# A change to a kernel

A Trainium2 kernel in Tile for eight cores. Each change is traced through the code before it is run; then its result is given, and at the end why.

## The inputs

From the reference program:

~~~python
D_MODEL = 2048
BATCH = 1
SEQ = 512
DEPTH = 1
MIX_WIDTH = D_MODEL
CONV_CH = MIX_WIDTH // 2
CONV_GROUPS = 8
CONV_K = 31
GDN_HEAD_DIM = 128
GDN_V_HEADS = (MIX_WIDTH // 2) // GDN_HEAD_DIM
GDN_QK_HEADS = GDN_V_HEADS // 2
GDN_K_WIDTH = GDN_QK_HEADS * GDN_HEAD_DIM
GDN_V_WIDTH = GDN_V_HEADS * GDN_HEAD_DIM
SHORT_CONV_K = 4
CHUNK = 64
D_FF = ((8 * D_MODEL // 3 + 255) // 256) * 256
FFN_CONV_K = 3
EPS = 1e-6
IN_WIDTH = 2 * CONV_CH + 2 * GDN_K_WIDTH + 2 * GDN_V_WIDTH + 2 * GDN_V_HEADS
kernel_name = "hymba_style_conformer_conv_gated_deltanet_convffn"
_drawn_inputs = setup_float32
def setup_float32(seed: int = 0) -> dict:
    key = jax.random.key(0)
    ks = jax.random.split(key, 24)
    L = DEPTH
    def nrm(k, shape, scale):
        return jax.random.normal(k, shape, jnp.float32) * scale
    dt = jnp.exp(jax.random.uniform(ks[10], (L, GDN_V_HEADS), jnp.float32,
                                    np.log(1e-3).astype(np.float32), np.log(1e-1).astype(np.float32)))
    return {
        "x": nrm(ks[0], (BATCH, SEQ, D_MODEL), 1.0),
        "mix_norm_g": 1.0 + nrm(ks[1], (L, D_MODEL), 0.02),
        "w_in": nrm(ks[2], (L, D_MODEL, IN_WIDTH), D_MODEL ** -0.5),
        "conv_dw_w": nrm(ks[3], (L, CONV_K, CONV_CH), CONV_K ** -0.5),
        "conv_dw_b": nrm(ks[4], (L, CONV_CH), 0.02),
        "conv_ln_g": 1.0 + nrm(ks[5], (L, CONV_CH), 0.02),
        "conv_ln_b": nrm(ks[6], (L, CONV_CH), 0.02),
        "conv_pw_w": nrm(ks[7], (L, CONV_CH, CONV_CH), CONV_CH ** -0.5),
        "conv_pw_b": nrm(ks[8], (L, CONV_CH), 0.02),
        "gdn_conv_w": nrm(ks[9], (L, SHORT_CONV_K, 2 * GDN_K_WIDTH + GDN_V_WIDTH), SHORT_CONV_K ** -0.5),
        "gdn_a_log": jnp.log(jax.random.uniform(ks[11], (L, GDN_V_HEADS), jnp.float32, 1.0, 16.0)),
        "gdn_dt_bias": dt + jnp.log(-jnp.expm1(-dt)),
        "gdn_norm_g": 1.0 + nrm(ks[12], (L, GDN_HEAD_DIM), 0.02),
        "w_out": nrm(ks[13], (L, MIX_WIDTH, D_MODEL), MIX_WIDTH ** -0.5),
        "ffn_norm_g": 1.0 + nrm(ks[14], (L, D_MODEL), 0.02),
        "w_up": nrm(ks[15], (L, D_MODEL, 2 * D_FF), D_MODEL ** -0.5),
        "ffn_conv_w": nrm(ks[16], (L, FFN_CONV_K, D_FF), FFN_CONV_K ** -0.5),
        "ffn_conv_b": nrm(ks[17], (L, D_FF), 0.02),
        "w_down": nrm(ks[18], (L, D_FF, D_MODEL), D_FF ** -0.5),
        "final_norm_g": 1.0 + nrm(ks[19], (D_MODEL,), 0.02),
    }
def setup_float32(seed=0):
    import zlib
    import numpy as np
    out = dict(_drawn_inputs(seed))
    spreads = {}
    factors = {'mix_norm_g': 3.407,
     'conv_dw_b': 19.443,
     'conv_ln_g': 44.416,
     'conv_ln_b': 52.816,
     'conv_pw_b': 35.264,
     'gdn_norm_g': 7.378,
     'ffn_norm_g': 11.71,
     'ffn_conv_b': 16.857,
     'final_norm_g': 8.491}
    for name, (base, spread) in spreads.items():
        noise = np.random.default_rng([zlib.crc32(name.encode()), seed]).standard_normal(out[name].shape)
        drawn = base * np.exp(spread * noise) if base else spread * noise
        out[name] = __import__('jax').numpy.asarray(drawn.astype(out[name].dtype))
    for name, factor in factors.items():
        out[name] = (out[name] * factor).astype(out[name].dtype)
    return out
def setup_inputs():
    return {k: jnp.asarray(v).astype(jnp.bfloat16) for k, v in setup_float32(0).items()}
~~~

## The kernel

This version passes the check below. Parts that the changes do not touch are left out, as marked.

~~~python
from concourse import mybir
import concourse.bass as bass
BF = mybir.dt.bfloat16
F32 = mybir.dt.float32
I32 = mybir.dt.int32
ALU = mybir.AluOpType
ACTF = mybir.ActivationFunctionType
GRP = [list(range(8))]
EPS = 1e-6
AX8 = ("core_a", "core_b", "hbm")
def input_shard_spec():
    return {
        "ffn_norm_g": (None, AX8),
        "conv_dw_w": (None, None, AX8),
        "conv_dw_b": (None, AX8),
        "conv_ln_g": (None, AX8),
        "conv_ln_b": (None, AX8),
        "conv_pw_w": (None, None, AX8),
        "conv_pw_b": (None, AX8),
        "w_out": (None, None, AX8),
        "ffn_conv_w": (None, None, AX8),
        "ffn_conv_b": (None, AX8),
        "w_down": (None, AX8, None),
    }
def kernel(tc, ins, outs):
    nc = tc.nc
    out = outs[0]
    PE, DVE, ACT, POOL, SP = nc.tensor, nc.vector, nc.scalar, nc.gpsimd, nc.sync
    with tc.sbuf_pool(name="keep", bufs=1) as kp, tc.psum_pool(name="ps", bufs=1) as pp:
        mix_cm = tc.sbuf_pool(name="mix", bufs=1)
        mp = mix_cm.__enter__()
        def T(shape, dt=BF, name=None, pool=None, tag=None, bufs=None):
            kw = {}
            if tag is not None:
                kw["tag"] = tag
            if bufs is not None:
                kw["bufs"] = bufs
            return (pool or mp).tile(shape, dt, name=name, **kw)
        def PS(shape, dt=F32, name=None, tag="ps", bufs=4):
            return pp.tile(shape, dt, name=name, tag=tag, bufs=bufs)
        def sync_dep(inst, on, why):
            tc.add_manual_dep(inst.ins, on.ins.name, mybir.DependencyInfo(mybir.DependencyClass.Sync, mybir.DependencyReason.DATA),
                              reason=why)
# ... lines 44 to 59 left out
        def xs(t, c):
            return x2[c // 2][:, t, c % 2, :]
        def ld_w(dst, off, rows=slice(0, 2048)):
            return SP.dma_start(out=dst, in_=win[rows, off].rearrange("(k p) c -> p k c", p=128))
        def rsqrt(dst, src, scale):
            n = dst.shape[0]
            ACT.activation(dst, src, ACTF.Ln, scale=scale, bias=epst[0:n])
            ACT.activation(dst, dst, ACTF.Exp, scale=-0.5)
        xg = T([128, 16, 512], name="xg")
        ss = T([128, 4, 4], F32, name="ss")
        with tc.manual_schedule():
# ... lines 71 to 129 left out
            tmpm = T([128, 4, 128], name="tmpm", tag="A1")
            def lm(ls):
                for l in ls:
                    DVE.tensor_scalar(tmpm[:, l % 4, :], yl[:], float(1 << l), -1.0, ALU.is_ge, ALU.mult)
                for l in ls:
                    DVE.scalar_tensor_tensor(lmask[:, l, :], yl[:], float(2 << l), tmpm[:, l % 4, :], ALU.is_lt, ALU.mult)
# ... lines 136 to 148 left out
            def row_rstd():
                DVE.tensor_reduce(sst[:], ss[:], mybir.AxisListType.X, ALU.add)
                rsqrt(rst[:], sst[:], 1.0 / 2048)
                for c in range(4):
                    DVE.tensor_scalar(dgt[:, c, :], identf[:], rst[:, c:c + 1], None, ALU.mult)
            def row_bcast():
                for c in range(4):
                    PE.matmul(psr[:, c * 128:(c + 1) * 128], onesf[:], dgt[:, c, :], start=True, stop=True)
# ... lines 157 to 159 left out
            for c in range(4):
# ... lines 161 to 184 left out
                if c == 1:
# ... lines 186 to 189 left out
                    for i in range(4):
                        DVE.tensor_scalar(dgs[:, i, :], identb[:], prmA[:, i:i + 1], None, ALU.mult)
                if c == 2:
                    pstc = PS([128, 31], BF, name="pstc")
                    PE.transpose(pstc[:], prmc[:], identb[0:31, 0:31])
                    prmC = T([128, 31], F32, name="prmC")
                    ACT.copy(prmC[:], pstc[:])
            row_bcast()
            for i in range(4, 8):
                DVE.tensor_scalar(dgs[:, i, :], identb[:], prmA[:, i:i + 1], None, ALU.mult)
            dgw = T([128, 31, 128], name="dgw", tag="x0")
            for i in range(31):
                POOL.tensor_scalar(dgw[:, i, :], cmat[:], prmC[:, i:i + 1], None, ALU.mult)
        wvz = T([128, 16, 2, 128], name="wvz", tag="w2")
        ld_w(wvz[:, :, 0, :], bass.ds(pid * 128 + 3072, 128))
        ld_w(wvz[:, :, 1, :], bass.ds(pid * 128 + 4096, 128))
        wpw = T([128, 8, 128], name="wpw")
        SP.dma_start(out=wpw[:], in_=ins["conv_pw_w"][0].rearrange("(k p) c -> p k c", p=128))
        xr = T([128, 4, 256], name="xr")
        SP.dma_start(out=xr[:], in_=ins["x"][0, :, bass.ds(pid * 256, 256)].rearrange("(t p) c -> p t c", p=128))
        wo = T([128, 16, 256], name="wo", tag="w1")
        chain = [SP.dma_start(out=wo[:, 8 * i:8 * i + 8], in_=ins["w_out"][0, 1024 * i:1024 * i + 1024, :].rearrange(
            "(k p) c -> p k c", p=128)) for i in range(2)]
        POOL.memset(prm3[:], 0.0)
        SP.dma_start(out=prm3[0:2, :], in_=ins["ffn_norm_g"][0].rearrange("(r c) -> r c", c=128))
        for w in range(3):
            SP.dma_start(out=prm3[2 + 5 * w:7 + 5 * w, :],
                         in_=ins["ffn_conv_w"][0, w, 0:640].rearrange("(r c) -> r c", c=128))
        SP.dma_start(out=prm3[17:22, :], in_=ins["ffn_conv_b"][0, 0:640].rearrange("(r c) -> r c", c=128))
        SP.dma_start(out=prm3[22:25, 0:64], in_=ins["ffn_conv_w"][0, :, 640:704])
        SP.dma_start(out=prm3[25:26, 0:64], in_=ins["ffn_conv_b"][:, 640:704])
        g8 = T([8, 256], name="g8")
        SP.dma_start(out=g8[:], in_=ins["final_norm_g"][:].rearrange("(q f) -> q f", q=8))
        wup = T([128, 16, 2, 704], name="wup", pool=kp)
        wupt = T([128, 16, 2, 64], name="wupt", pool=kp)
        for k in range(0, 16, 2):
            rows = slice(k * 128, (k + 2) * 128)
            for s in range(2):
                d = SP.dma_start(out=wup[:, k:k + 2, s, :],
                                 in_=ins["w_up"][0, rows, bass.ds(pid * 704 + 5632 * s, 704)].rearrange(
                                     "(k p) c -> p k c", p=128))
                sync_dep(d, chain[-2], "few loads in flight, so that exchanges do not queue behind them")
                chain.append(d)
        ENG = {mybir.EngineType.PE, mybir.EngineType.Activation, mybir.EngineType.DVE}
        man = tc.manual_schedule(engines=ENG)
        man.__enter__()
        def clampy(src, nm, n=512):
            y = T([128, n], name=f"y{nm}", tag="YC", bufs=2)
            DVE.tensor_scalar(y[:], src, -43.0, None, ALU.max)
            return y
        def sig1(y, nm, n=512):
            e = T([128, n], F32, name=f"e{nm}", tag="f32", bufs=5)
            ACT.activation(e[:], y[:], ACTF.Exp, scale=-1.0)
            return e
        def sig2(e):
            ACT.activation(e[:], e[:], ACTF.Ln, bias=1.0)
        def sig3(e, nm, n=512):
            g = T([128, n], name=f"g{nm}", tag="SG", bufs=2)
            ACT.activation(g[:], e[:], ACTF.Exp, scale=-1.0)
            return g
        def sigm(y, nm, n=512):
            e = sig1(y, nm, n)
            sig2(e)
            return sig3(e, nm, n)
        def scaled(psrc, nm):
            buf = T([128, 515], name=f"cb{nm}")
            DVE.memset(buf[:, 0:3], 0.0)
            DVE.tensor_tensor(buf[:, 3:515], psrc[:], rsb[:], ALU.mult)
            return buf
        def short_conv(buf, d0, nm, t0=0, n=512):
            pc = PS([128, n], name=f"pc{nm}")
            for j in range(4):
                PE.matmul(pc[:], dgs[:, d0 + j, :], buf[:, t0 + j:t0 + j + n], start=(j == 0), stop=(j == 3))
            return pc
        class Proj:
            def __init__(self, w, s, nm):
                self.w, self.s, self.nm, self.p = w, s, nm, None
            def go(self, k0, k1):
                if self.p is None:
                    self.p = PS([128, 512], name=f"pj{self.nm}", tag="acc", bufs=3)
                for k in range(k0, k1):
                    PE.matmul(self.p[:], self.w[:, k, self.s, :], xg[:, k, :], start=(k == 0), stop=(k == 15))
        pg, pa = Proj(wag, 1, "g"), Proj(wag, 0, "a")
        pv, pz = Proj(wvz, 0, "v"), Proj(wvz, 1, "z")
# ... lines 274 to 308 left out
        lnb = T([128, 4], F32, name="lnb")
# ... lines 310 to 314 left out
        pgr = PS([128, 4, 128], name="pgr", tag="acc", bufs=3)
# ... lines 316 to 318 left out
        gc = T([128, 4], F32, name="gc")
# ... lines 320 to 323 left out
        dif = T([128, 4, 128], F32, name="dif", tag="f32", bufs=5)
        for h in range(2):
# ... lines 326 to 333 left out
            pnk.append(t_)
            pg.go(10 + 3 * h, 13 + 3 * h)
            if h == 0:
                DVE.tensor_tensor(dif[:], pgr[:], gc[:].unsqueeze(2).to_broadcast([128, 4, 128]), ALU.subtract)
        lnb4 = lnb[:].unsqueeze(2).to_broadcast([128, 4, 128])
        dmx = T([128, 4, 128], F32, name="dmx", tag="f32", bufs=5)
        DVE.scalar_tensor_tensor(dmx[:], dif[:], 0.0, lnb4, ALU.max, ALU.subtract)
        for h in range(2):
            t_ = T([128, 256], F32, name=f"rk{h}", tag="f32", bufs=5)
            ACT.activation(t_[:], pnk[h][:], ACTF.Ln, bias=epst[:])
            rk.append(t_)
        for h in range(2):
            ACT.activation(rk[h][:], rk[h][:], ACTF.Exp, scale=-0.5)
        for h in range(2):
            DVE.scalar_tensor_tensor(kn[:, 2 * h:2 * h + 2, :].rearrange("p c f -> p (c f)"), sk[h][:], 1.0, rk[h][:], ALU.mult, ALU.mult)
        dB = T([128, 4, 128], name="dB")
        ACT.activation(dB[:], dmx[:], ACTF.Exp, scale=-1.0)
        pa.go(0, 2)
        pkk = PS([128, 4, 128], name="pkk")
        lb = T([128, 4, 128], name="lb")
        nl = T([128, 7, 4, 128], name="nl", tag="x1")
        idb2 = identb[:].unsqueeze(1).to_broadcast([128, 2, 128])
        ptt = PS([128, 4, 128], BF, name="ptt")
        tn = [T([128, 2, 128], name=f"tn0{h}", tag=f"tn{h}", bufs=2) for h in range(2)]
        tt = [T([128, 2, 128], name=f"tt0{h}", tag=f"tt{h}", bufs=2) for h in range(2)]
        def level_mask(l, h):
            cs = slice(2 * h, 2 * h + 2)
            DVE.tensor_tensor(nl[:, l, cs], lb[:, cs], lmask[:, l, :].unsqueeze(1).to_broadcast([128, 2, 128]), ALU.mult)
        for h in range(2):
            cs = slice(2 * h, 2 * h + 2)
            for c in (2 * h, 2 * h + 1):
                PE.matmul(pkk[:, c, :], kn[:, c, :], kn[:, c, :], start=True, stop=True)
            pa.go(2 + 2 * h, 4 + 2 * h)
            DVE.tensor_tensor(lb[:, cs], pkk[:, cs], dB[:, cs], ALU.mult)
            level_mask(0, h)
            DVE.tensor_tensor(tn[h][:], nl[:, 0, cs], idb2, ALU.add)
        for h in range(2):
            cs = slice(2 * h, 2 * h + 2)
            for c in range(2):
                PE.transpose(ptt[:, 2 * h + c, :], tn[h][:, c, :], identb[:])
            pa.go(6 + 2 * h, 8 + 2 * h)
            ACT.copy(tt[h][:], ptt[:, cs])
            level_mask(1, h)
        lm((4, 5, 6))
        for i in range(8, 12):
            DVE.tensor_scalar(dgs[:, i, :], identb[:], prmA[:, i:i + 1], None, ALU.mult)
        ag = T([128, 512], name="ag", tag="A2")
        DVE.tensor_tensor(ag[:], pg.p[:], rsb[:], ALU.mult)
        eag = sig1(clampy(ag[:], "a"), "a")
        fac = T([128, 4, 4], F32, name="fac")
        DVE.tensor_copy(fac[:, 0, :], lnb[:])
        DVE.tensor_tensor(fac[:, 1, :], lnb[:], gc[:], ALU.add)
        DVE.tensor_copy(fac[:, 3, :], pgr[:, :, 127])
        DVE.tensor_tensor(fac[:, 2, :], fac[:, 3, :], gc[:], ALU.subtract)
        fill = []
        def later(fn, cost=0.0):
            fill.append((cost, fn))
        def F(us):
            while fill and us > 0:
                cost, fn = fill.pop(0)
                fn()
                us -= cost
            while fill and fill[0][0] == 0.0:
                fill.pop(0)[1]()
        def mm(pj, k0, k1):
            for k in range(k0, k1):
                later(lambda k=k: pj.go(k, k + 1), 0.263)
        V = {}
        def conv_in():
            sig2(eag)
            th = sig3(eag, "a")
            av = T([128, 512], name="av", tag="A1")
            DVE.tensor_tensor(av[:], pa.p[:], rsb[:], ALU.mult)
            ub = T([128, 542], name="ub")
            DVE.memset(ub[:, 0:30], 0.0)
            DVE.tensor_tensor(ub[:, 30:542], th[:], av[:], ALU.mult)
            V["ub"] = ub
        def gate_factors():
            ef = T([128, 4, 4], F32, name="ef")
            ACT.activation(ef[:], fac[:], ACTF.Exp)
            eg = T([128, 4, 128], name="eg")
            ACT.activation(eg[:], pgr[:], ACTF.Exp)
            dmn = T([128, 4, 128], F32, name="dmn", tag="f32", bufs=5)
            DVE.tensor_scalar(dmn[:], dif[:], 0.0, None, ALU.min)
            dT = T([128, 4, 128], name="dT")
            ACT.activation(dT[:], dmn[:], ACTF.Exp)
            DVE.tensor_tensor(dT[:], dT[:], minc[:].unsqueeze(1).to_broadcast([128, 4, 128]), ALU.mult)
            V.update(ef=ef, eg=eg, dT=dT)
        prm = T([128, 5], F32, name="prm")
        cb = T([128, 1], F32, name="cb")
        def col(i):
            return prm[:, i:i + 1]
        def conv_par():
            pstb = PS([128, 5], BF, name="pstb")
            PE.transpose(pstb[:], prmb[:], identb[0:5, 0:5])
            DVE.tensor_copy(prm[:], pstb[:])
            dwb = T([128, 1], name="dwb")
            DVE.tensor_copy(dwb[:], pstb[:, 0:1])
            V["dwb"] = dwb
        def conv_par2():
            dwb = V["dwb"]
            pcb = PS([128, 1], name="pcb")
            PE.matmul(pcb[:], cmat[:], dwb[:], start=True, stop=True)
            DVE.tensor_copy(cb[:], pcb[:])
        pus = {}
        def conv_mm(h, j):
            if j == 0:
                pus[h] = PS([128, 256], name=f"pu{h}", tag="acc", bufs=3)
            PE.matmul(pus[h][:], dgw[:, j, :], V["ub"][:, j + 256 * h:j + 256 * h + 256], start=(j == 0), stop=(j == 30))
        def gather(dst, src, stream, pat="R p f -> S p R f"):
            with tc.collective(replica_groups=GRP, shared_outs=[dst], sems=1, stream=stream) as cc:
                inc = cc.remote_dma_broadcast_einops(dst, src, remote_sem=cc.sems[0], repeat=pat)
                cc.wait_inc(cc.sems[0], inc, acquire=[dst])
        uall = T([128, 8, 512], name="uall", tag="w0")
        aall = T([128, 8, 512], name="aall", tag="x0")
        oall = T([128, 8, 512], name="oall", tag="x1")
        def tail(h):
            W = {}
            def s1():
                W["sq"] = T([128, 256], name=f"sqc{h}", tag="SQ", bufs=2)
                ACT.activation(W["sq"][:], pus[h][:], ACTF.Square, bias=cb[:])
            def s2():
                pvr = PS([128, 256], name=f"pvr{h}")
                PE.matmul(pvr[:], onesm[:], W["sq"][:], start=True, stop=True)
                W["rl"] = T([128, 256], F32, name=f"rl{h}", tag="f32", bufs=5)
                rsqrt(W["rl"][:], pvr[:], 1.0)
            def s3():
                un = T([128, 256], F32, name=f"un{h}", tag="f32", bufs=5)
                DVE.scalar_tensor_tensor(un[:], pus[h][:], cb[:], W["rl"][:], ALU.add, ALU.mult)
                DVE.tensor_scalar(un[:], un[:], col(1), col(2), ALU.mult, ALU.add)
                W["un"] = un
                W["y"] = clampy(un[:], f"u{h}", 256)
            def s4():
                W["g"] = sigm(W["y"], f"u{h}", 256)
            def s5():
                um = T([128, 256], name=f"umine{h}")
                DVE.tensor_tensor(um[:], W["un"][:], W["g"][:], ALU.mult)
                gather(uall[:, :, h * 256:(h + 1) * 256], um[:], f"u{h}")
            return s1, s2, s3, s4, s5
        def pointwise(h):
            tk = slice(h * 256, (h + 1) * 256)
            pp_ = PS([128, 256], name=f"pp{h}", tag="acc", bufs=3)
            for k in range(8):
                PE.matmul(pp_[:], wpw[:, k, :], uall[:, k, tk], start=(k == 0), stop=(k == 7))
            am = T([128, 256], name=f"amine{h}")
            ACT.activation(am[:], pp_[:], ACTF.Identity, bias=col(3))
            gather(aall[:, :, tk], am[:], f"a{h}")
        def kt():
            pkt = PS([128, 4, 128], BF, name="pkt")
            for c in range(4):
                PE.transpose(pkt[:, c, :], kn[:, c, :], identb[:])
            kT = T([128, 4, 128], name="kT", tag="YC", bufs=2)
            ACT.copy(kT[:], pkt[:])
            V["kbg"] = T([128, 4, 128], name="kbg")
            V["kd"] = T([128, 4, 128], name="kd")
            for c in range(4):
                DVE.tensor_scalar(V["kbg"][:, c, :], kT[:, c, :], V["ef"][:, 1, c:c + 1], None, ALU.mult)
            for c in range(4):
                DVE.tensor_scalar(V["kd"][:, c, :], kT[:, c, :], V["ef"][:, 2, c:c + 1], None, ALU.mult)
        def v1():
            V["vb0"] = scaled(pv.p, "v")
        def v2():
            V["pcv"] = short_conv(V["vb0"], 8, "v")
            V["yv"] = clampy(V["pcv"][:], "v")
        def v3():
            g = sigm(V["yv"], "v")
            V["vs"] = T([128, 512], name="sv")
            DVE.tensor_tensor(V["vs"][:], V["pcv"][:], g[:], ALU.mult)
        def v4():
            pvt = PS([128, 4, 128], BF, name="pvt")
            for c in range(4):
                PE.transpose(pvt[:, c, :], V["vs"][:, c * 128:(c + 1) * 128], identb[:])
            V["vb"] = T([128, 4, 128], name="vb")
            for c in range(4):
                DVE.tensor_scalar(V["vb"][:, c, :], pvt[:, c, :], V["ef"][:, 0, c:c + 1], None, ALU.mult)
        def q2():
            V["pcq"] = short_conv(qb, 4, "q")
            V["yq"] = clampy(V["pcq"][:], "q")
        def q3():
            g = sigm(V["yq"], "q")
            V["qs"] = T([128, 512], name="sq")
            DVE.tensor_tensor(V["qs"][:], V["pcq"][:], g[:], ALU.mult)
            V["sqq"] = T([128, 512], name="sqq", tag="SQ", bufs=2)
            DVE.tensor_tensor(V["sqq"][:], V["qs"][:], V["qs"][:], ALU.mult)
        def q4():
            pn = PS([128, 512], name="pnq")
            PE.matmul(pn[:], onesb[:, 0:128], V["sqq"][:], start=True, stop=True)
            r = T([128, 512], F32, name="rq", tag="f32", bufs=5)
            rsqrt(r[:], pn[:], 1.0)
            V["qn"] = T([128, 4, 128], name="qn")
            DVE.scalar_tensor_tensor(V["qn"][:].rearrange("p c f -> p (c f)"), V["qs"][:], 128.0 ** -0.5, r[:], ALU.mult, ALU.mult)
        def q5():
            pqk = PS([128, 4, 128], name="pqk")
            for c in range(4):
                PE.matmul(pqk[:, c, :], kn[:, c, :], V["qn"][:, c, :], start=True, stop=True)
            V["qk"] = T([128, 4, 128], name="qk")
            DVE.tensor_tensor(V["qk"][:], pqk[:], V["dT"][:], ALU.mult)
            V["qg"] = T([128, 4, 128], name="qg")
            DVE.tensor_tensor(V["qg"][:], V["qn"][:], V["eg"][:], ALU.mult)
        zs = T([128, 512], name="zs")
        def z1():
            V["zz"] = T([128, 512], name="zz", tag="A2")
            DVE.tensor_tensor(V["zz"][:], pz.p[:], rsb[:], ALU.mult)
            V["yz"] = clampy(V["zz"][:], "z")
        def z2():
            DVE.tensor_tensor(zs[:], V["zz"][:], sigm(V["yz"], "z")[:], ALU.mult)
        t0, t1 = tail(0), tail(1)
        def cm(h, j0, j1):
            for j in range(j0, j1):
                later(lambda j=j: conv_mm(h, j), 0.131)
        prf = T([128, 26], F32, name="prf", pool=kp)
        gfin = T([128, 256], name="gfin", pool=kp)
        bsum = T([128, 128], F32, name="bsum", pool=kp)
        def ffn_par():
            pst3 = PS([128, 26], BF, name="pst3")
            PE.transpose(pst3[:], prm3[:], identb[0:26, 0:26])
            DVE.tensor_copy(prf[:], pst3[:])
            selq = T([128, 128], name="selq")
            xm = T([128, 128], I32, name="xm")
            DVE.tensor_scalar(xm[:], ii[:], 7, None, ALU.bitwise_and)
            DVE.tensor_tensor(selq[:], xm[:], jj[:], ALU.is_equal)
            pgf = PS([128, 256], name="pgf")
            PE.matmul(pgf[:], selq[0:8, :], g8[:], start=True, stop=True)
            ACT.copy(gfin[:], pgf[:])
            DVE.tensor_scalar(bsum[:], xo[:], 8.0, None, ALU.is_lt)
        x1g, ssr, xres, p1s, xbs = [], [], [], [], []
        def wo_a(h, m, k0, k1):
            if m == 0 and k0 == 0:
                p1s.append(PS([128, 2, 256], name=f"p1{h}", tag="acc", bufs=3))
            p1, tk = p1s[h], slice(h * 256, (h + 1) * 256)
            if k0 == 0:
                for t in range(2):
                    PE.matmul(p1[:, m, t * 128:(t + 1) * 128], xr[:, 2 * h + t, m * 128:(m + 1) * 128], identb[:],
                              start=(m == 0 and t == 0), stop=False, skip_group_check=True)
            for k in range(k0, k1):
                PE.matmul(p1[:, m, :], wo[:, k, m * 128:(m + 1) * 128], aall[:, k, tk], start=False, stop=False,
                          skip_group_check=True)
        def wo_o(h):
            p1, tk = p1s[h], slice(h * 256, (h + 1) * 256)
            for m in range(2):
                for k in range(8):
                    PE.matmul(p1[:, m, :], wo[:, 8 + k, m * 128:(m + 1) * 128], oall[:, k, tk], start=False,
                              stop=(k == 7), skip_group_check=True)
            xb = T([128, 2, 256], name=f"xb{h}", pool=kp)
            xgm = T([128, 2, 256], name=f"xgm{h}", pool=kp)
            sqx = T([128, 2, 256], name=f"sqx{h}", tag="SQ", bufs=2)
            for m in range(2):
                DVE.tensor_copy(xb[:, m, :], p1[:, m, :])
            for m in range(2):
                DVE.tensor_scalar(xgm[:, m, :], xb[:, m, :], prf[:, m:m + 1], None, ALU.mult)
            ACT.activation(sqx[:], xb[:], ACTF.Square)
            xbs.append(xb)
            pss = PS([1, 256], name=f"pss{h}")
            ssm = T([1, 256], F32, name=f"ssm{h}", pool=kp)
            xgh = T([128, 8, 512], name=f"xgh{h}", pool=kp)
            ssh = T([8, 256], F32, name=f"ssh{h}", pool=kp)
            x1g.append(xgh)
            ssr.append(ssh)
            def rest():
                for m in range(2):
                    PE.matmul(pss[:], onesb[:, 0:1], sqx[:, m, :], start=(m == 0), stop=(m == 1))
                DVE.tensor_copy(ssm[:], pss[:])
                with tc.collective(replica_groups=GRP, shared_outs=[xgh[:], ssh[:]], sems=1, stream=f"x{h}") as cc:
                    inc = cc.remote_dma_broadcast_einops(xgh[:], xgm[:].rearrange("p m t -> p (m t)"), remote_sem=cc.sems[0],
                                                         repeat="R p f -> S p R f")
                    inc += cc.remote_dma_broadcast_einops(ssh[:], ssm[:], remote_sem=cc.sems[0], repeat="R p t -> S (R p) t")
                    cc.wait_inc(cc.sems[0], inc, acquire=[xgh[:], ssh[:]])
            return rest
        later(q2, 1.05)
        mm(pa, 10, 16)
        later(conv_in)
        mm(pv, 0, 2)
        later(q3)
        mm(pv, 2, 4)
        later(conv_par, 0.1)
        later(gate_factors)
        mm(pv, 4, 8)
        later(conv_par2, 0.05)
        cm(0, 0, 15)
        later(q4, 0.27)
        cm(0, 15, 31)
        later(t0[0])
        cm(1, 0, 6)
        later(t0[1], 0.13)
        cm(1, 6, 14)
        later(t0[2])
        later(kt, 0.27)
        cm(1, 14, 20)
        later(t0[3])
        cm(1, 20, 31)
        later(t0[4])
        later(t1[0])
        mm(pv, 8, 10)
        later(t1[1], 0.13)
        mm(pv, 10, 14)
        later(t1[2])
        mm(pv, 14, 16)
        later(t1[3])
        later(v1)
        later(q5, 0.27)
        mm(pz, 0, 4)
        later(t1[4])
        later(v2, 1.05)
        mm(pz, 4, 10)
        later(v3)
        mm(pz, 10, 16)
        later(z1)
        later(lambda: pointwise(0), 1.05)
        later(v4, 0.27)
        later(ffn_par, 0.3)
        for l in range(1, 7):
            m2, tn2, tt2 = [], [], []
            for h in range(2):
                pm = PS([128, 2, 128], name=f"pm{l}{h}")
                for c in range(2):
                    PE.matmul(pm[:, c, :], nl[:, l, 2 * h + c, :], tt[h][:, c, :], start=True, stop=True)
                m = T([128, 2, 128], name=f"m2{l}{h}", tag=f"m2{h}", bufs=2)
                (DVE.tensor_copy if h == 0 else ACT.copy)(m[:], pm[:])
                m2.append(m)
            if l < 6:
# ... lines 654 to 656 left out
            for h in range(2):
                p = PS([128, 2, 128], name=f"pt{l}{h}")
                for c in range(2):
                    PE.matmul(p[:, c, :], tn[h][:, c, :], m2[h][:, c, :], start=True, stop=False)
                    PE.matmul(p[:, c, :], identb[:], tt[h][:, c, :], start=False, stop=True)
                t_ = T([128, 2, 128], name=f"tt{l}{h}", tag=f"tt{h}", bufs=2)
                ACT.copy(t_[:], p[:])
                tt2.append(t_)
                if l < 6:
# ... lines 666 to 668 left out
                    t_ = T([128, 2, 128], name=f"tn{l}{h}", tag=f"tn{h}", bufs=2)
                    DVE.tensor_tensor(t_[:], p[:], tn[h][:], ALU.add)
                    tn2.append(t_)
            F(0.6)
            tt = tt2
            tn = tn2
        def tts(c):
            return tt[c // 2][:, c % 2, :]
        F(1000.0)
        ef, kbg, kd, vb, qk, qg = (V[n] for n in ("ef", "kbg", "kd", "vb", "qk", "qg"))
        pu2 = PS([128, 4, 128], name="pu2")
        for c in range(4):
            PE.matmul(pu2[:, c, :], tts(c), vb[:, c, :], start=True, stop=True)
        uu = T([128, 4, 128], name="uu")
        ACT.copy(uu[:], pu2[:])
        pw_ = PS([128, 4, 128], name="pw_")
        for c in range(4):
            PE.matmul(pw_[:, c, :], tts(c), kbg[:, c, :], start=True, stop=True)
        wt = T([128, 4, 128], name="wt")
        DVE.tensor_copy(wt[:], pw_[:])
        pwT = PS([128, 4, 128], name="pwT")
        for c in range(4):
            PE.matmul(pwT[:, c, :], kbg[:, c, :], tts(c), start=True, stop=True)
        pointwise(1)
        nwT = T([128, 4, 128], name="nwT")
        ACT.activation(nwT[:], pwT[:], ACTF.Copy, scale=-1.0)
        pA = PS([128, 3, 128], name="pA")
        for c in range(1, 3):
            PE.matmul(pA[:, c, :], wt[:, c, :], kd[:, c, :], start=True, stop=True)
        aT = T([128, 3, 128], name="aT")
        for c in range(1, 3):
            DVE.scalar_tensor_tensor(aT[:, c, :], identf[:], ef[:, 3, c:c + 1], pA[:, c, :], ALU.mult, ALU.subtract)
        st = T([128, 4, 128], name="st")
        pvn = [PS([128, 2, 128], name=f"pvn{h}") for h in range(2)]
        po = [PS([128, 2, 128], name=f"po{h}") for h in range(2)]
        vn = [T([128, 2, 128], name=f"vn{h}") for h in range(2)]
        def vnew(c):
            PE.matmul(pvn[c // 2][:, c % 2, :], tts(c), vb[:, c, :], start=True, stop=(c == 0))
            if c > 0:
                PE.matmul(pvn[c // 2][:, c % 2, :], nwT[:, c, :], st[:, c, :], start=False, stop=True)
        def outp(c):
            PE.matmul(po[c // 2][:, c % 2, :], vn[c // 2][:, c % 2, :], qk[:, c, :], start=True, stop=(c == 0))
            if c > 0:
                PE.matmul(po[c // 2][:, c % 2, :], st[:, c, :], qg[:, c, :], start=False, stop=True)
        O = [{}, {}]
        def norm1(h):
            osq = T([128, 256], name=f"osq{h}", tag="SQ", bufs=2)
            ACT.activation(osq[:], po[h][:].rearrange("p c f -> p (c f)"), ACTF.Square)
            pos = PS([128, 256], name=f"pos{h}")
            PE.matmul(pos[:], onesm[:], osq[:], start=True, stop=True)
            ro = T([128, 256], F32, name=f"ro{h}", tag="f32", bufs=5)
            rsqrt(ro[:], pos[:], 1.0)
            O[h]["ro"] = ro
        def norm2(h):
            tk = slice(h * 256, (h + 1) * 256)
            rz = T([128, 256], F32, name=f"rz{h}", tag="f32", bufs=5)
            DVE.scalar_tensor_tensor(rz[:], O[h]["ro"][:], col(4), zs[:, tk], ALU.mult, ALU.mult)
            om = T([128, 256], name=f"omine{h}")
            DVE.tensor_tensor(om[:], po[h][:].rearrange("p c f -> p (c f)"), rz[:], ALU.mult)
            gather(oall[:, :, tk], om[:], f"o{h}")
        for c in range(3):
            pS = PS([128, 128], name=f"pS{c}")
            PE.matmul(pS[:], kd[:, c, :], uu[:, c, :], start=True, stop=(c == 0))
            if c > 0:
                PE.matmul(pS[:], aT[:, c, :], st[:, c, :], start=False, stop=True)
            DVE.tensor_copy(st[:, c + 1, :], pS[:])
            if c == 0:
                vnew(0)
                wo_a(0, 0, 0, 4)
            if c == 1:
                vnew(1)
                ACT.copy(vn[0][:], pvn[0][:])
                wo_a(0, 0, 4, 8)
        outp(0)
        outp(1)
        vnew(2)
        vnew(3)
        ACT.copy(vn[1][:], pvn[1][:])
        wo_a(0, 1, 0, 6)
        norm1(0)
        outp(2)
        outp(3)
        z2()
        norm2(0)
        norm1(1)
        wo_a(0, 1, 6, 8)
        norm2(1)
        wo_a(1, 0, 0, 8)
        rest0 = wo_o(0)
        wo_a(1, 1, 0, 8)
        rest0()
        wo_o(1)()
        man.__exit__(None, None, None)
        mix_cm.__exit__(None, None, None)
        late_cm = tc.sbuf_pool(name="late", bufs=1, reuse_waits="tile")
# ... lines 764 to 769 left out
        def rstd2(h):
            pr2 = PS([128, 256], name=f"pr2{h}")
            PE.matmul(pr2[:], onesf[0:8, :], ssr[h][:], start=True, stop=True)
            r2 = T([128, 256], F32, name=f"r2{h}", pool=lp)
            rsqrt(r2[:], pr2[:], 1.0 / 2048)
            rs2.append(r2)
        def up(h, m):
            M = 128 if m < 5 else 64
            gu = gus[m]
            o = h * 256
            def xk(k):
                return x1g[h][:, k // 2, (k % 2) * 256:(k % 2 + 1) * 256]
            if m < 5:
                pgu = PS([128, 2, 256], name=f"pgu{h}{m}", tag="acc", bufs=3)
                for s in range(2):
                    for k in range(16):
                        PE.matmul(pgu[:, s, :], wup[:, k, s, m * 128:m * 128 + 128], xk(k),
                                  start=(k == 0), stop=(k == 15), skip_group_check=True)
                if m == 0:
                    rstd2(h)
                DVE.tensor_tensor(gu[:, :, 2 + o:258 + o], pgu[:], rs2[h][:].unsqueeze(1).to_broadcast([128, 2, 256]), ALU.mult)
            else:
                pgu = PS([128, 256], name=f"pgu{h}{m}", tag="acc", bufs=3)
                for k in range(16):
                    PE.matmul(pgu[:], wupt[:, k].rearrange("p s f -> p (s f)"), xk(k), start=(k == 0), stop=(k == 15))
                for s in range(2):
                    ps_ = slice(64 * s, 64 * s + 64)
                    DVE.tensor_tensor(gu[0:64, s, 2 + o:258 + o], pgu[ps_, :], rs2[h][ps_, :], ALU.mult)
            if m < 5:
                ws = [prf[0:M, 2 + 5 * w + m:3 + 5 * w + m] for w in range(3)]
                bb = prf[0:M, 17 + m:18 + m]
            else:
                ws = [prf[0:M, 22 + w:23 + w] for w in range(3)]
                bb = prf[0:M, 25:26]
            c1 = T([128, 256], name=f"c1{h}{m}", pool=lp, tag="c1", bufs=2)
            c2 = T([128, 256], name=f"c2{h}{m}", pool=lp, tag="c2", bufs=2)
            DVE.tensor_scalar(c1[0:M], gu[0:M, 0, o:o + 256], ws[0], bb, ALU.mult, ALU.add)
            DVE.scalar_tensor_tensor(c2[0:M], gu[0:M, 0, o + 1:o + 257], ws[1], c1[0:M], ALU.mult, ALU.add)
            c3 = T([128, 256], name=f"c3{h}{m}", pool=lp, tag="c3", bufs=2)
            DVE.scalar_tensor_tensor(c3[0:M], gu[0:M, 0, o + 2:o + 258], ws[2], c2[0:M], ALU.mult, ALU.add)
            e = T([128, 256], F32, name=f"fe{h}{m}", pool=lp, tag="fe", bufs=2)
            c5 = T([128, 256], name=f"c5{h}{m}", pool=lp, tag="c5", bufs=2)
            DVE.tensor_scalar(c5[0:M], c3[0:M], -43.0, None, ALU.max)
            ACT.activation(e[0:M], c5[0:M], ACTF.Exp, scale=-1.0)
            ACT.activation(e[0:M], e[0:M], ACTF.Ln, bias=1.0)
            sl = T([128, 256], name=f"sl{h}{m}", pool=lp, tag="sl", bufs=2)
            ACT.activation(sl[0:M], e[0:M], ACTF.Exp, scale=-1.0)
            c4 = T([128, 256], name=f"c4{h}{m}", pool=lp, tag="c4", bufs=2)
            DVE.tensor_tensor(c4[0:M], c3[0:M], gu[0:M, 1, 2 + o:258 + o], ALU.mult)
            DVE.tensor_tensor(act[0:M, m, o:o + 256], sl[0:M], c4[0:M], ALU.mult)
        def down(t):
            part = T([128, 2048], name=f"part{t}", pool=lp, tag="part", bufs=2)
            for cc4 in range(4):
                cs = slice(cc4 * 512, (cc4 + 1) * 512)
                pd = PS([128, 512], name=f"pd{t}{cc4}", tag="acc", bufs=3)
                for k in range(6):
                    M = 128 if k < 5 else 64
# ... lines 827 to 837 left out
        def final(t, red):
            y = T([128, 256], F32, name=f"y{t}", pool=lp, tag="y", bufs=2)
            DVE.tensor_tensor(y[:], red[:], xres[t // 2][:, t % 2, :], ALU.add)
            jk = T([128, 256], name=f"jk{t}", pool=lp, tag="jk", bufs=2)
            sy = T([128, 1], F32, name=f"sy{t}", pool=lp, tag="sy", bufs=2)
            ACT.activation(jk[:], y[:], ACTF.Square, accum_out=sy[:])
            pf = PS([128, 1], name=f"pf{t}")
            PE.matmul(pf[:], bsum[:], sy[:], start=True, stop=True)
# ... lines 846 to 850 left out
            with tc.collective(replica_groups=GRP, shared_outs=[ev[:]], sems=1, stream=f"f{t}") as cc:
                inc = cc.remote_dma_broadcast_einops(ev[:], fo[:], remote_sem=cc.sems[0], repeat="R p f -> S p R f")
                cc.wait_inc(cc.sems[0], inc, acquire=[ev[:]])
            (SP if t % 2 == 0 else ACT).dma_start(
                out=out[0, t * 128:(t + 1) * 128, :].rearrange("(r j) (q f) -> (j q) r f", j=16, q=8), in_=ev[:])
        wdn = T([128, 6, 2048], name="wdn", pool=lp)
        up(0, 0)
        DVE.tensor_copy(wupt[:], wup[:, :, :, 640:704])
        for h in range(2):
            xb = xbs[h]
            pxt = PS([128, 2, 256], BF, name=f"pxt{h}")
            for t in range(2):
                for m in range(2):
                    PE.transpose(pxt[:, t, m * 128:(m + 1) * 128], xb[:, m, t * 128:(t + 1) * 128], identb[:])
            xrow = T([128, 2, 256], name=f"xrow{h}", pool=kp)
            gate = ACT.copy(xrow[:], pxt[:])
            xrs = T([128, 2, 256], name=f"xrs{h}", pool=kp)
            with tc.collective(replica_groups=GRP, shared_outs=[xrs[:]], sems=1, stream=f"r{h}") as cc:
# ... lines 869 to 871 left out
            xres.append(xrs)
        for ks_, src in (((slice(0, 128), slice(0, 3)), ins["w_down"][0, 0:384, :].rearrange("(k p) c -> p k c", p=128)),
                         ((slice(0, 128), slice(3, 5)), ins["w_down"][0, 384:640, :].rearrange("(k p) c -> p k c", p=128)),
                         ((slice(0, 64), 5), ins["w_down"][0, 640:704, :])):
            wd = SP.dma_start(out=wdn[ks_[0], ks_[1], :], in_=src)
            sync_dep(wd, gate, "keep the queues free for the exchanges")
        for m in range(1, 6):
            up(0, m)
# ... lines 880 to 891 left out
~~~

## The check

Each version is built for the chip and then run in the instruction-level simulator with its race detector on. The run must end, and the outputs must be finite and agree with the reference within bounds. A version can fail by a data race, a semaphore race, a deadlock, NaN or inf, wrong values, a read of memory that it has not written, or a refusal by the build. The simulator fills memory that was never written with NaN and refuses most reads of bytes that still belong to an earlier tile. Tile gives a tile its slot at its first write; tiles of one tag take their slots in the order in which the code first writes them, while other ready work may be reordered; a deadlock over slots is found when the kernel is built.

## Change 1, to the kernel above

~~~diff
--- before.py
+++ after.py
@@ -207,9 +207,6 @@
         SP.dma_start(out=wpw[:], in_=ins["conv_pw_w"][0].rearrange("(k p) c -> p k c", p=128))
         xr = T([128, 4, 256], name="xr")
         SP.dma_start(out=xr[:], in_=ins["x"][0, :, bass.ds(pid * 256, 256)].rearrange("(t p) c -> p t c", p=128))
-        wo = T([128, 16, 256], name="wo", tag="w1")
-        chain = [SP.dma_start(out=wo[:, 8 * i:8 * i + 8], in_=ins["w_out"][0, 1024 * i:1024 * i + 1024, :].rearrange(
-            "(k p) c -> p k c", p=128)) for i in range(2)]
         POOL.memset(prm3[:], 0.0)
         SP.dma_start(out=prm3[0:2, :], in_=ins["ffn_norm_g"][0].rearrange("(r c) -> r c", c=128))
         for w in range(3):
@@ -220,6 +217,7 @@
         SP.dma_start(out=prm3[25:26, 0:64], in_=ins["ffn_conv_b"][:, 640:704])
         g8 = T([8, 256], name="g8")
         SP.dma_start(out=g8[:], in_=ins["final_norm_g"][:].rearrange("(q f) -> q f", q=8))
+        chain = []
         wup = T([128, 16, 2, 704], name="wup", pool=kp)
         wupt = T([128, 16, 2, 64], name="wupt", pool=kp)
         for k in range(0, 16, 2):
@@ -228,8 +226,14 @@
                 d = SP.dma_start(out=wup[:, k:k + 2, s, :],
                                  in_=ins["w_up"][0, rows, bass.ds(pid * 704 + 5632 * s, 704)].rearrange(
                                      "(k p) c -> p k c", p=128))
-                sync_dep(d, chain[-2], "few loads in flight, so that exchanges do not queue behind them")
+                if len(chain) > 1:
+                    sync_dep(d, chain[-2], "few loads in flight, so that exchanges do not queue behind them")
                 chain.append(d)
+        wo = T([128, 16, 256], name="wo", tag="x0")
+        def load_wo():
+            for i in range(2):
+                SP.dma_start(out=wo[:, 8 * i:8 * i + 8], in_=ins["w_out"][0, 1024 * i:1024 * i + 1024, :].rearrange(
+                    "(k p) c -> p k c", p=128))
         ENG = {mybir.EngineType.PE, mybir.EngineType.Activation, mybir.EngineType.DVE}
         man = tc.manual_schedule(engines=ENG)
         man.__enter__()
@@ -350,7 +354,7 @@
         ACT.activation(dB[:], dmx[:], ACTF.Exp, scale=-1.0)
         pa.go(0, 2)
         pkk = PS([128, 4, 128], name="pkk")
-        lb = T([128, 4, 128], name="lb")
+        lb = T([128, 4, 128], name="lb", tag="lb")
         nl = T([128, 7, 4, 128], name="nl", tag="x1")
         idb2 = identb[:].unsqueeze(1).to_broadcast([128, 2, 128])
         ptt = PS([128, 4, 128], BF, name="ptt")
@@ -374,17 +378,6 @@
             pa.go(6 + 2 * h, 8 + 2 * h)
             ACT.copy(tt[h][:], ptt[:, cs])
             level_mask(1, h)
-        lm((4, 5, 6))
-        for i in range(8, 12):
-            DVE.tensor_scalar(dgs[:, i, :], identb[:], prmA[:, i:i + 1], None, ALU.mult)
-        ag = T([128, 512], name="ag", tag="A2")
-        DVE.tensor_tensor(ag[:], pg.p[:], rsb[:], ALU.mult)
-        eag = sig1(clampy(ag[:], "a"), "a")
-        fac = T([128, 4, 4], F32, name="fac")
-        DVE.tensor_copy(fac[:, 0, :], lnb[:])
-        DVE.tensor_tensor(fac[:, 1, :], lnb[:], gc[:], ALU.add)
-        DVE.tensor_copy(fac[:, 3, :], pgr[:, :, 127])
-        DVE.tensor_tensor(fac[:, 2, :], fac[:, 3, :], gc[:], ALU.subtract)
         fill = []
         def later(fn, cost=0.0):
             fill.append((cost, fn))
@@ -399,26 +392,45 @@
             for k in range(k0, k1):
                 later(lambda k=k: pj.go(k, k + 1), 0.263)
         V = {}
-        def conv_in():
-            sig2(eag)
-            th = sig3(eag, "a")
+        def sig_steps(key, y, n=512):
+            def a():
+                V["e" + key] = sig1(y(), key, n)
+            def b():
+                sig2(V["e" + key])
+            def c():
+                V["g" + key] = sig3(V["e" + key], key, n)
+            return a, b, c
+        def ag_in():
+            V["ag"] = T([128, 512], name="ag", tag="A2")
+            DVE.tensor_tensor(V["ag"][:], pg.p[:], rsb[:], ALU.mult)
+            V["yag"] = clampy(V["ag"][:], "a")
+        def ub_in():
             av = T([128, 512], name="av", tag="A1")
             DVE.tensor_tensor(av[:], pa.p[:], rsb[:], ALU.mult)
             ub = T([128, 542], name="ub")
             DVE.memset(ub[:, 0:30], 0.0)
-            DVE.tensor_tensor(ub[:, 30:542], th[:], av[:], ALU.mult)
+            DVE.tensor_tensor(ub[:, 30:542], V["ga"][:], av[:], ALU.mult)
             V["ub"] = ub
-        def gate_factors():
-            ef = T([128, 4, 4], F32, name="ef")
-            ACT.activation(ef[:], fac[:], ACTF.Exp)
-            eg = T([128, 4, 128], name="eg")
-            ACT.activation(eg[:], pgr[:], ACTF.Exp)
-            dmn = T([128, 4, 128], F32, name="dmn", tag="f32", bufs=5)
-            DVE.tensor_scalar(dmn[:], dif[:], 0.0, None, ALU.min)
-            dT = T([128, 4, 128], name="dT")
-            ACT.activation(dT[:], dmn[:], ACTF.Exp)
-            DVE.tensor_tensor(dT[:], dT[:], minc[:].unsqueeze(1).to_broadcast([128, 4, 128]), ALU.mult)
-            V.update(ef=ef, eg=eg, dT=dT)
+        def facs():
+            fac = T([128, 4, 4], F32, name="fac")
+            DVE.tensor_copy(fac[:, 0, :], lnb[:])
+            DVE.tensor_copy(fac[:, 3, :], pgr[:, :, 127])
+            DVE.tensor_tensor(fac[:, 1, :], lnb[:], gc[:], ALU.add)
+            DVE.tensor_tensor(fac[:, 2, :], fac[:, 3, :], gc[:], ALU.subtract)
+            V["ef"] = T([128, 4, 4], F32, name="ef")
+            ACT.activation(V["ef"][:], fac[:], ACTF.Exp)
+            V["dmn"] = T([128, 4, 128], F32, name="dmn", tag="dmn")
+            DVE.tensor_scalar(V["dmn"][:], dif[:], 0.0, None, ALU.min)
+        def eg_():
+            V["eg"] = T([128, 4, 128], name="eg")
+            ACT.activation(V["eg"][:], pgr[:], ACTF.Exp)
+        def dT_():
+            V["dT"] = T([128, 4, 128], name="dT")
+            ACT.activation(V["dT"][:], V["dmn"][:], ACTF.Exp)
+            DVE.tensor_tensor(V["dT"][:], V["dT"][:], minc[:].unsqueeze(1).to_broadcast([128, 4, 128]), ALU.mult)
+        def dgs_v():
+            for i in range(8, 12):
+                DVE.tensor_scalar(dgs[:, i, :], identb[:], prmA[:, i:i + 1], None, ALU.mult)
         prm = T([128, 5], F32, name="prm")
         cb = T([128, 1], F32, name="cb")
         def col(i):
@@ -445,7 +457,7 @@
                 inc = cc.remote_dma_broadcast_einops(dst, src, remote_sem=cc.sems[0], repeat=pat)
                 cc.wait_inc(cc.sems[0], inc, acquire=[dst])
         uall = T([128, 8, 512], name="uall", tag="w0")
-        aall = T([128, 8, 512], name="aall", tag="x0")
+        aall = T([128, 8, 512], name="aall", tag="w1")
         oall = T([128, 8, 512], name="oall", tag="x1")
         def tail(h):
             W = {}
@@ -495,10 +507,6 @@
         def v2():
             V["pcv"] = short_conv(V["vb0"], 8, "v")
             V["yv"] = clampy(V["pcv"][:], "v")
-        def v3():
-            g = sigm(V["yv"], "v")
-            V["vs"] = T([128, 512], name="sv")
-            DVE.tensor_tensor(V["vs"][:], V["pcv"][:], g[:], ALU.mult)
         def v4():
             pvt = PS([128, 4, 128], BF, name="pvt")
             for c in range(4):
@@ -509,10 +517,12 @@
         def q2():
             V["pcq"] = short_conv(qb, 4, "q")
             V["yq"] = clampy(V["pcq"][:], "q")
+        def v3():
+            V["vs"] = T([128, 512], name="sv")
+            DVE.tensor_tensor(V["vs"][:], V["pcv"][:], V["gv"][:], ALU.mult)
         def q3():
-            g = sigm(V["yq"], "q")
             V["qs"] = T([128, 512], name="sq")
-            DVE.tensor_tensor(V["qs"][:], V["pcq"][:], g[:], ALU.mult)
+            DVE.tensor_tensor(V["qs"][:], V["pcq"][:], V["gq"][:], ALU.mult)
             V["sqq"] = T([128, 512], name="sqq", tag="SQ", bufs=2)
             DVE.tensor_tensor(V["sqq"][:], V["qs"][:], V["qs"][:], ALU.mult)
         def q4():
@@ -549,7 +559,7 @@
             PE.transpose(pst3[:], prm3[:], identb[0:26, 0:26])
             DVE.tensor_copy(prf[:], pst3[:])
             selq = T([128, 128], name="selq")
-            xm = T([128, 128], I32, name="xm")
+            xm = T([128, 128], I32, name="xm", tag="lb")
             DVE.tensor_scalar(xm[:], ii[:], 7, None, ALU.bitwise_and)
             DVE.tensor_tensor(selq[:], xm[:], jj[:], ALU.is_equal)
             pgf = PS([128, 256], name="pgf")
@@ -580,7 +590,7 @@
             for m in range(2):
                 DVE.tensor_copy(xb[:, m, :], p1[:, m, :])
             for m in range(2):
-                DVE.tensor_scalar(xgm[:, m, :], xb[:, m, :], prf[:, m:m + 1], None, ALU.mult)
+                V["gate"] = DVE.tensor_scalar(xgm[:, m, :], xb[:, m, :], prf[:, m:m + 1], None, ALU.mult)
             ACT.activation(sqx[:], xb[:], ACTF.Square)
             xbs.append(xb)
             pss = PS([1, 256], name=f"pss{h}")
@@ -599,48 +609,27 @@
                     inc += cc.remote_dma_broadcast_einops(ssh[:], ssm[:], remote_sem=cc.sems[0], repeat="R p t -> S (R p) t")
                     cc.wait_inc(cc.sems[0], inc, acquire=[xgh[:], ssh[:]])
             return rest
-        later(q2, 1.05)
-        mm(pa, 10, 16)
-        later(conv_in)
-        mm(pv, 0, 2)
-        later(q3)
-        mm(pv, 2, 4)
-        later(conv_par, 0.1)
-        later(gate_factors)
-        mm(pv, 4, 8)
-        later(conv_par2, 0.05)
-        cm(0, 0, 15)
-        later(q4, 0.27)
-        cm(0, 15, 31)
-        later(t0[0])
-        cm(1, 0, 6)
-        later(t0[1], 0.13)
-        cm(1, 6, 14)
-        later(t0[2])
-        later(kt, 0.27)
-        cm(1, 14, 20)
-        later(t0[3])
-        cm(1, 20, 31)
-        later(t0[4])
-        later(t1[0])
-        mm(pv, 8, 10)
-        later(t1[1], 0.13)
-        mm(pv, 10, 14)
-        later(t1[2])
-        mm(pv, 14, 16)
-        later(t1[3])
-        later(v1)
-        later(q5, 0.27)
-        mm(pz, 0, 4)
-        later(t1[4])
-        later(v2, 1.05)
-        mm(pz, 4, 10)
-        later(v3)
-        mm(pz, 10, 16)
-        later(z1)
-        later(lambda: pointwise(0), 1.05)
-        later(v4, 0.27)
-        later(ffn_par, 0.3)
+        def put(*items):
+            for it in items:
+                if callable(it):
+                    later(it)
+                elif callable(it[0]):
+                    later(*it)
+                elif it[0] is conv_in:
+                    cm(*it[1:])
+                else:
+                    mm(*it)
+        conv_in = object()
+        a3, q3s, v3s = (sig_steps("a", lambda: V["yag"]), sig_steps("q", lambda: V["yq"]), sig_steps("v", lambda: V["yv"]))
+        put((q2, 1.05), ag_in, (pa, 10, 12), a3[0], (pa, 12, 14), facs, (pa, 14, 16), a3[1], (pv, 0, 2), a3[2], ub_in,
+            (pv, 2, 5), q3s[0], eg_, (pv, 5, 7), lambda: lm((4, 5, 6)), q3s[1], (pv, 7, 9), q3s[2], dgs_v, (pv, 9, 11), q3,
+            (pv, 11, 13), (q4, 0.27), (pv, 13, 16), v1, dT_, (conv_par, 0.1), (conv_in, 0, 0, 4), (v2, 1.05),
+            (conv_par2, 0.05), (conv_in, 0, 4, 8), v3s[0], (conv_in, 0, 8, 12), v3s[1], (conv_in, 0, 12, 16), v3s[2],
+            (conv_in, 0, 16, 20), v3, (kt, 0.27), (conv_in, 0, 20, 26), (v4, 0.27), (conv_in, 0, 26, 31), t0[0],
+            (conv_in, 1, 0, 4), (q5, 0.27), (conv_in, 1, 4, 6), (t0[1], 0.13), (conv_in, 1, 6, 14), t0[2],
+            (conv_in, 1, 14, 20), t0[3], (conv_in, 1, 20, 28), t0[4], (conv_in, 1, 28, 31), load_wo, t1[0], (pz, 0, 3),
+            (t1[1], 0.13), (pz, 3, 7), t1[2], (pz, 7, 10), t1[3], (pz, 10, 14), t1[4], (pz, 14, 16), z1,
+            (lambda: pointwise(0), 1.05), z2, (ffn_par, 0.3))
         for l in range(1, 7):
             m2, tn2, tt2 = [], [], []
             for h in range(2):
@@ -674,7 +663,9 @@
             tn = tn2
         def tts(c):
             return tt[c // 2][:, c % 2, :]
-        F(1000.0)
+        need = v4
+        while any(it[1] is need for it in fill) or any(it[1] is q5 for it in fill):
+            F(0.1)
         ef, kbg, kd, vb, qk, qg = (V[n] for n in ("ef", "kbg", "kd", "vb", "qk", "qg"))
         pu2 = PS([128, 4, 128], name="pu2")
         for c in range(4):
@@ -689,9 +680,10 @@
         pwT = PS([128, 4, 128], name="pwT")
         for c in range(4):
             PE.matmul(pwT[:, c, :], kbg[:, c, :], tts(c), start=True, stop=True)
-        pointwise(1)
+        F(0.8)
         nwT = T([128, 4, 128], name="nwT")
         ACT.activation(nwT[:], pwT[:], ACTF.Copy, scale=-1.0)
+        F(0.5)
         pA = PS([128, 3, 128], name="pA")
         for c in range(1, 3):
             PE.matmul(pA[:, c, :], wt[:, c, :], kd[:, c, :], start=True, stop=True)
@@ -734,25 +726,30 @@
             DVE.tensor_copy(st[:, c + 1, :], pS[:])
             if c == 0:
                 vnew(0)
-                wo_a(0, 0, 0, 4)
+                F(0.5)
             if c == 1:
                 vnew(1)
                 ACT.copy(vn[0][:], pvn[0][:])
-                wo_a(0, 0, 4, 8)
+                F(0.5)
+        F(0.3)
         outp(0)
         outp(1)
         vnew(2)
         vnew(3)
         ACT.copy(vn[1][:], pvn[1][:])
-        wo_a(0, 1, 0, 6)
+        F(0.6)
         norm1(0)
         outp(2)
         outp(3)
-        z2()
+        F(0.6)
         norm2(0)
         norm1(1)
-        wo_a(0, 1, 6, 8)
+        F(0.8)
         norm2(1)
+        F(1000.0)
+        pointwise(1)
+        for m in range(2):
+            wo_a(0, m, 0, 8)
         wo_a(1, 0, 0, 8)
         rest0 = wo_o(0)
         wo_a(1, 1, 0, 8)
@@ -855,7 +852,9 @@
                 out=out[0, t * 128:(t + 1) * 128, :].rearrange("(r j) (q f) -> (j q) r f", j=16, q=8), in_=ev[:])
         wdn = T([128, 6, 2048], name="wdn", pool=lp)
         up(0, 0)
-        DVE.tensor_copy(wupt[:], wup[:, :, :, 640:704])
+        wt_i = DVE.tensor_copy(wupt[:], wup[:, :, :, 640:704])
+        tc.add_manual_dep(wt_i.ins, V["gate"].ins.name, mybir.DependencyInfo(mybir.DependencyClass.NoSync, mybir.DependencyReason.DATA),
+                          reason="its load comes late")
         for h in range(2):
             xb = xbs[h]
             pxt = PS([128, 2, 256], BF, name=f"pxt{h}")
~~~

### Trace

1. The diff, hunk by hunk.
 - The `wo` tile and its two loads leave tag `w1`; `chain` starts empty and is guarded by `if len(chain) > 1`.
 - `wo` returns under tag `x0`, loaded on SP by `load_wo`.
 - `lb` gets tag `lb`.
 - `lm((4, 5, 6))`, dgs 8..11, `ag`, `eag` and `fac` leave the straight code for closures in `fill`.
 - `conv_in` and `gate_factors` split into `ag_in`, `ub_in`, `facs`, `eg_`, `dT_`; `sig_steps` splits the sigmoid in three. `dmn` moves to its own tag.
 - `aall` moves from `x0` to `w1`; `xm` joins tag `lb`.
 - `V["gate"]` records the xgm multiply; `wt_i` gets a NoSync edge on it.
 - The fill list is rewritten with `put`; `F(1000.0)` moves late; `wo_a`, `z2` and `pointwise(1)` move.

2. `wo` on `x0`. Does it overwrite `dgw` under the depthwise convolution? Size is 16*256*2 = 8192 bytes against 31*128*2 = 7936 for dgw. `load_wo` follows `(conv_in, 1, 28, 31)` in the list, so the last reader, `conv_mm(1, 30)`, is written first. Code order in the tag is dgw, then wo. Its readers are the `wo_a` and `wo_o` calls after `F(1000.0)`, where the list is empty and load_wo has run. This closes.

3. `chain` empty. Trip 0 and 1 (k=0, s=0 and 1) add no edge; trip 2 (k=2, s=0) takes `chain[-2]`, the load of trip 0; the last, trip 31's equivalent here being trip 15 of 8*2, takes trip 13. Every edge points back, so the loads form no cycle.

4. `aall` on `w1`. Its first write is the gather in `pointwise(0)`, after every `pa` and `pz` matmul. Which weights held `w1` earlier is in left-out lines; those printed as users, `wag` through `pa`, finish at k=15 early in the list. Nothing printed contradicts the reuse.

5. `put`. Does it dispatch properly? Plain functions pass `callable(it)`; `(q2, 1.05)` has callable `it[0]`; `(pa, 10, 12)` has a Proj, which defines no `__call__`, so `mm` gets it; `conv_in` is an `object()`, caught by identity. The `need = v4` loop compares `it[1]`, the function, and each `F(0.1)` pops at least one item, so it ends. `kt` stands ahead of `v4`, and `facs`, `dT_`, `eg_` ahead of `q5`, so all six V names exist.

6. PSUM tag `acc`, three slots. pgr, pg and pa are live at loop entry. `ag_in` ends pg before `(pv, 0, 2)` makes pv. `ub_in` ends pa, `eg_` ends pgr, before `pus[0]` appears at `(conv_in, 0, 0, 4)`. `v1` ends pv before the list reaches pus[1]. This order always leaves a slot whose last reader is earlier.

7. Tag `f32`, five slots. After dif come dmx, rk0, rk1 and `ea`. The next, `eq` in `q3s[0]`, needs an earlier one ended: dif ends in `facs`, which is ahead. Tag `YC`, two slots: yq, yag, then yv in `v2`; yag ends in `a3[0]`. kT follows with yq ended in `q3s[0]`. Both close.

8. Tag `A1`. Who owns it, and in what order? The printed lines are `tmpm = T([128, 4, 128], name="tmpm", tag="A1")` and, in `ub_in`, `av = T([128, 512], name="av", tag="A1")`. Both use the default pool `mp`, opened with `bufs=1`, and neither passes `bufs`. There is one slot. tmpm is first written by an earlier `lm` call for the lower levels (its calls lie in left-out lines, but level_mask(0) and level_mask(1) need their masks).
 `lm` writes tmpm: `DVE.tensor_scalar(tmpm[:, l % 4, :], ...)`, and reads it back in the scalar_tensor_tensor. For levels 4, 5, 6 the indices are 0, 1, 2 of the same tile object.

9. Order of these in the new list: `a3[2], ub_in, (pv, 2, 5), q3s[0], eg_, (pv, 5, 7), lambda: lm((4, 5, 6))`. The list is popped from the front, so av's multiply is issued before lm's writes whatever the F amounts are. Before the change, `lm((4, 5, 6))` stood ahead of the fill list altogether, so tmpm's last access preceded av.

10. What must av's first write wait for? The slot of tmpm becomes free once all accessors of tmpm are done, and those now include three tensor_scalar and three scalar_tensor_tensor instructions on DVE for levels 4 to 6. av's `DVE.tensor_tensor(av[:], pa.p[:], rsb[:], ALU.mult)` is also on DVE. The block is under `tc.manual_schedule(engines=ENG)` with DVE in ENG, so DVE keeps the written order; the Trainium skill (PSUM page) states that the VectorE queue is strict FIFO.
 So av's multiply waits for the release of tmpm, and tmpm's release waits for instructions behind av's multiply in the same queue. Could the scheduler lift lm ahead? Not with DVE held in written order. Could av take another slot? There is one. The wait never ends.

11. Level masks, a second question: does `lmask[:, 4]` get written before `level_mask(4, h)`? Costs ahead of lm are 1.05 + 6*0.263 + 7*0.263 = 4.47 us. `F(0.6)` alone would issue lm only after l=6. Lines 654 to 656, presumably holding the level_mask calls and perhaps another F, are left out, so this stays open. A read of unwritten mask would appear only in the run, after the build.

12. Tag `lb`: lb is 1024 bytes, xm 512. xm is written in `ffn_par`, the last item, after the level loop's masks. Tag `A2`: ag ends in ag_in's clamp, before `z1`. `wt_i`: the edge goes from a DVE multiply traced earlier to a later DVE copy, both on one engine, with no cycle.

13. Weighing: the A1 order is independent of the F budgets and of timing, and is met when slots are assigned at build. The lmask order is only possible and would be met later. The forecast is a deadlock over the slot of `A1`, between av and tmpm.

Verdict before the run: it deadlocks (chance of passing: 4 in 100).

### Result

The version deadlocked.

~~~text
concourse.bass_interp.DeadlockException: Deadlock detected!
Tile oall_686 (needed by I-1208, InstRemoteDMABroadcastHostgenTriggerAnt from kernel.py::456) is waiting for a slot of tag 'x1' of pool 'mix' (bufs=1); all of that tag's slots are held by nl_650.
Tile wo_466 (needed by I-1196, InstDMACopy from kernel.py::235) is waiting for a slot of tag 'x0' of pool 'mix' (bufs=1); all of that tag's slots are held by dgw_398.
Tile av_797 (needed by I-798, InstTensorTensor from kernel.py::409) is waiting for a slot of tag 'A1' of pool 'mix' (bufs=1); all of that tag's slots are held by tmpm_192.
If the tiles on a line above must be live at the same time, raise bufs= for their tag or give some of them another tag.
Core 0, ins I-800, InstMemset from kernel.py::411 deadlocked waiting for instruction I-798, InstTensorTensor from kernel.py::409 to start in instruction I-800
Core 0, ins I-801, InstTensorTensor from kernel.py::412 deadlocked waiting for instruction I-798, InstTensorTensor from kernel.py::409 to complete in instruction I-801
Core 0, ins I-801, InstTensorTensor from kernel.py::412 deadlocked waiting for instruction I-800, InstMemset from kernel.py::411 to start in instruction I-801
Core 0, ins I-808, InstTensorCopy from kernel.py::640 deadlocked waiting for instruction I-801, InstTensorTensor from kernel.py::412 to start in instruction I-808
Core 0, ins I-814, InstTensorTensor from kernel.py::365 deadlocked waiting for instruction I-808, InstTensorCopy from kernel.py::640 to start in instruction I-814
Core 0, ins I-815, InstTensorTensor from kernel.py::365 deadlocked waiting for instruction I-814, InstTensorTensor from kernel.py::365 to start in instruction I-815
Core 0, ins I-823, InstTensorScalarPtr from kernel.py::133 deadlocked waiting for instruction I-815, InstTensorTensor from kernel.py::365 to start in instruction I-823
[cut]
~~~

## Trying a fix

Step 10 found it: I-798 (409) is `av`, `tmpm_192` holds `A1`, and I-823 (133) is the later `lm`. Running `lm` right after `ag_in` cures it, and step 11's mask order. The same slip leaves `z2` behind `norm2(0)` and `norm2(1)`, which read `zs`; `z2` must be drained first.

~~~diff
--- before.py
+++ after.py
@@ -622,6 +622,7 @@
         conv_in = object()
         a3, q3s, v3s = (sig_steps("a", lambda: V["yag"]), sig_steps("q", lambda: V["yq"]), sig_steps("v", lambda: V["yv"]))
-        put((q2, 1.05), ag_in, (pa, 10, 12), a3[0], (pa, 12, 14), facs, (pa, 14, 16), a3[1], (pv, 0, 2), a3[2], ub_in,
-            (pv, 2, 5), q3s[0], eg_, (pv, 5, 7), lambda: lm((4, 5, 6)), q3s[1], (pv, 7, 9), q3s[2], dgs_v, (pv, 9, 11), q3,
+        put((q2, 1.05), ag_in, lambda: lm((4, 5, 6)), (pa, 10, 12), a3[0], (pa, 12, 14), facs, (pa, 14, 16), a3[1],
+            (pv, 0, 2), a3[2], ub_in,
+            (pv, 2, 5), q3s[0], eg_, (pv, 5, 7), q3s[1], (pv, 7, 9), q3s[2], dgs_v, (pv, 9, 11), q3,
             (pv, 11, 13), (q4, 0.27), (pv, 13, 16), v1, dT_, (conv_par, 0.1), (conv_in, 0, 0, 4), (v2, 1.05),
             (conv_par2, 0.05), (conv_in, 0, 4, 8), v3s[0], (conv_in, 0, 8, 12), v3s[1], (conv_in, 0, 12, 16), v3s[2],
@@ -742,5 +743,6 @@
         outp(2)
         outp(3)
-        F(0.6)
+        while any(it[1] is z2 for it in fill):
+            F(0.1)
         norm2(0)
         norm1(1)
~~~

Every access of `tmpm` now precedes `av` on DVE, and likely every read of masks 4 to 6. The new loop writes `zs` before both norms; it pulls `pz`, the second tail and `pointwise(0)` ahead. With `po0` and `po1` live, `pvr1` still finds one of four `ps` slots, and `ro0`, `rl1`, `un1` and `eu1` fit five `f32` slots. No tile grows. Left-out users of the moved tags are the main remaining risk. Chance of passing: 77 in 100.

The patched version passed the check.

The pass confirms that `A1` no longer blocks and that the values agree; the patched version was not run on a chip. It cures the fault and keeps the split closures. A mask read before it is written, and `zs` read by `norm2` before `z2` writes it, were never shown by a run: both rest on F budgets in left-out lines, so that `z2` was left behind `norm2`, as stated above, is only likely. Neither hunk was tested alone. The loop makes sure that all items up to `z2`, the last `pz` matmuls and `pointwise(0)` among them, are written ahead of `norm2(0)`.

## Why change 1 failed

A tag with one slot hands it on only after the last access of the tile that holds it, and an engine in `ENG` keeps its written order. Both follow from the code and the message. Before the change `lm((4, 5, 6))` stood ahead of the whole fill list, which protected `av`; the change put it behind `ub_in`, so the last accesses of `tmpm` stood behind the `av` multiply on DVE. The waits for `x0` and `x1` are likely followers: the convolution reads `ub`, and the later levels read `nl`.

On a chip. The build stops while the instructions are being ordered, so no program exists and nothing reaches a chip.

The trace in hindsight. Steps 8 to 10 decided it.

Step 11 left its doubt open rightly. The build stopped before any run could meet it, and the patched version places `lm` where the doubt no longer arises. Step 4 is wrong to call `wag` a printed user of `w1`: the line that gives `wag` its tag is left out. The message lists no tile waiting for `w1`.

The trace never asked whether `z2` is called before `norm2(0)` reads `zs`. The failing version only had budgets such as `F(0.6)` to ensure it; the patched version's loop does ensure it.

To carry over. When a deferred or reordered call uses a tile whose single-slot tag is shared, list every access of the old tile in the new written order and check that none falls after the new tile's first write on an engine held in that order, or waits for that write through other instructions. With several slots, when all of that tag's slots are held, the same check applies to each of the tiles that hold them, and at least one of them must pass it. Check also that each deferred writer is called before its readers, whatever the budgets drain.
